# A change to a kernel

A Trainium2 kernel in raw Bass. Each change is traced through the code before it is run; then its result is given, and at the end why.

## The inputs

From the reference program:

~~~python
D_MODEL = 1024
BATCH = 1
SEQ = 1024
DEPTH = 1
HEAD_DIM = 64
N_HEADS = 8
N_KV_HEADS = 2
GQA_GROUP = N_HEADS // N_KV_HEADS
ATTN_WIDTH = N_HEADS * HEAD_DIM
KV_WIDTH = N_KV_HEADS * HEAD_DIM
POOL_WIDTH = D_MODEL // 2
POOL_WINDOWS = (2, 4, 8, 16)
N_POOL_GROUPS = len(POOL_WINDOWS)
POOL_GROUP_DIM = POOL_WIDTH // N_POOL_GROUPS
MAX_POOL_WINDOW = max(POOL_WINDOWS)
IN_WIDTH = ATTN_WIDTH + 2 * KV_WIDTH + POOL_WIDTH
MIX_WIDTH = ATTN_WIDTH + POOL_WIDTH
WINDOW = 128
BLOCK = 128
ROT_DIM = HEAD_DIM // 4
ROPE_THETA = 500000.0
D_FF = 4 * D_MODEL
N_MOD = 6
EPS = 1e-6
MAX_START = 1024
kernel_name = "hybrid_swa_sink_pool_adaln_block"
_drawn_inputs = setup_inputs
def setup_inputs(seed: int = 0) -> dict:
    key = jax.random.key(seed)
    ks = jax.random.split(key, 20)
    f32 = jnp.float32
    nrm = lambda k, shape, s: jax.random.normal(k, shape, f32) * s
    x = nrm(ks[0], (BATCH, SEQ, D_MODEL), 1.0)
    c = nrm(ks[1], (BATCH, D_MODEL), 1.0)
    start = jax.random.randint(ks[2], (BATCH, 1), 0, MAX_START, dtype=jnp.int32)
    positions = (start + jnp.arange(SEQ, dtype=jnp.int32)[None, :]).astype(jnp.int32)
    return {
        "x": x,
        "c": c,
        "positions": positions,
        "w_ada": nrm(ks[3], (DEPTH, D_MODEL, N_MOD * D_MODEL), 0.5 * D_MODEL ** -0.5),
        "b_ada": nrm(ks[4], (DEPTH, N_MOD * D_MODEL), 0.01),
        "norm1_g": 1.0 + nrm(ks[5], (DEPTH, D_MODEL), 0.05),
        "w_in": nrm(ks[6], (DEPTH, D_MODEL, IN_WIDTH), D_MODEL ** -0.5),
        "q_norm_g": 1.0 + nrm(ks[7], (DEPTH, HEAD_DIM), 0.05),
        "k_norm_g": 1.0 + nrm(ks[8], (DEPTH, HEAD_DIM), 0.05),
        "attn_sinks": nrm(ks[9], (DEPTH, N_HEADS), 0.5),
        "pool_w": nrm(ks[10], (DEPTH, N_POOL_GROUPS, POOL_GROUP_DIM, POOL_GROUP_DIM), POOL_GROUP_DIM ** -0.5),
        "pool_scale": 1.0 + nrm(ks[11], (DEPTH, POOL_WIDTH), 0.1),
        "w_o": nrm(ks[12], (DEPTH, MIX_WIDTH, D_MODEL), MIX_WIDTH ** -0.5),
        "norm2_g": 1.0 + nrm(ks[13], (DEPTH, D_MODEL), 0.05),
        "w_mlp_in": nrm(ks[14], (DEPTH, D_MODEL, D_FF), D_MODEL ** -0.5),
        "w_mlp_out": nrm(ks[15], (DEPTH, D_FF, D_MODEL), D_FF ** -0.5),
    }
def setup_inputs(seed=0):
    import zlib
    import numpy as np
    out = dict(_drawn_inputs(seed))
    spreads = {}
    factors = {'b_ada': 3.505,
     'norm1_g': 5.162,
     'q_norm_g': 8.0,
     'k_norm_g': 8.0,
     'attn_sinks': 200.0,
     'pool_scale': 2.726,
     'norm2_g': 7.256}
    for name, (base, spread) in spreads.items():
        noise = np.random.default_rng([zlib.crc32(name.encode()), seed]).standard_normal(out[name].shape)
        drawn = base * np.exp(spread * noise) if base else spread * noise
        out[name] = __import__('jax').numpy.asarray(drawn.astype(out[name].dtype))
    for name, factor in factors.items():
        out[name] = (out[name] * factor).astype(out[name].dtype)
    return out
~~~

## The kernel

This version passes the check below. Parts that the changes do not touch are left out, as marked.

~~~python
from contextlib import ExitStack
import concourse.bass as bass
import numpy as np
from concourse import mybir
P = 128
F32 = mybir.dt.float32
F32R = mybir.dt.float32r
BF16 = mybir.dt.bfloat16
I32 = mybir.dt.int32
ALU = mybir.AluOpType
ACT = mybir.ActivationFunctionType
AX_X = mybir.AxisListType.X
HEAD_DIM = 64
POOL_WINDOWS = (2, 4, 8, 16)
# ... lines 15 to 18 left out
MAX_WINDOW = max(POOL_WINDOWS)
# ... lines 20 to 33 left out
def build(nc, x, c, positions, w_ada, b_ada, norm1_g, w_in, q_norm_g, k_norm_g, attn_sinks,
# ... lines 35 to 39 left out
    PW = pool_scale.shape[1]
    AW = NH * HEAD_DIM
    KVW = (IN - AW - PW) // 2
    NKV = KVW // HEAD_DIM
    G = NH // NKV
    NP = pool_w.shape[1]
    NT = S // P
# ... lines 47 to 50 left out
    BAND = P + MAX_WINDOW
# ... lines 52 to 54 left out
    assert NT == 8 and KD == 8 and G == 4 and NKV == 2 and NP == 4 and D == 1024
# ... lines 56 to 62 left out
    with ExitStack() as ctx:
        def sem(name):
            return ctx.enter_context(nc.semaphore(name))
        def sb(name, shape, dt=F32):
            return ctx.enter_context(nc.sbuf_tensor(name, shape, dt))
        KB = 1024
        def over(name, shape, at, dt=F32):
            with ExitStack() as hold:
                if at:
                    hold.enter_context(nc.sbuf_tensor(name + "_below", [P, at // 4], F32))
                return hold.enter_context(nc.sbuf_tensor(name, shape, dt))
# ... lines 74 to 96 left out
        AT_SLOTS, AT_RAW, AT_ACC, AT_R, AT_H, AT_TOP = 0, 32 * KB, 48 * KB, 52 * KB, 132 * KB, 196 * KB
        slots = over("slots", [P, NT, D], AT_SLOTS)
        raw = over("raw", [P, RING, 1024], AT_RAW)
        acc = over("acc", [P, D], AT_ACC)
        with ExitStack() as mix_ctx:
            mix_ctx.enter_context(nc.sbuf_tensor("below_mix", [P, AT_R // 4], F32))
# ... lines 103 to 114 left out
            pr = mb("probs", [P, NKV, G, 2 * P])
            pTh = mb("pT_hi", [P, NKV, 2, G, P], F32R)
            pTl = mb("pT_lo", [P, NKV, 2, G, P], F32R)
            usb = mb("u_rows", [P, 2, PW])
            pooledT = mb("pooledT", [P, PW])
            poolw = mb("pool_w", [P, NP, P])
            band = mb("band", [P, NP, BAND])
            carry = mb("carry", [P, NP, MAX_WINDOW])
            mask = mb("mask", [P, 3 * P])
            gqk = mb("gqk", [P, 2, HEAD_DIM])
            trig = mb("trig", [P, NT, 4, HALF])
            rot = squares[:, AW + KVW:D].rearrange("p (j h a f) -> p j h a f", j=2, a=2, f=HALF)
            junk = pooledT[:, :].bitcast(BF16)
        junk_late = squares[:, 0:D // 2].bitcast(BF16)
        hT1 = over("hT_second", [P, 2, KD, P], AT_R + 123 * KB, F32R)
        woh = over("w_o_hi", [P, KD, D], AT_R, F32R)
        wol = over("w_o_lo", [P, KD, D], AT_R + 32 * KB, F32R)
        g1b = over("g1_rows", [P, D], AT_R + 64 * KB)
        mTh = over("mixT_hi", [P, KD, P], AT_R + 68 * KB, F32R)
        mTl = over("mixT_lo", [P, KD, P], AT_R + 72 * KB, F32R)
        hx = over("hx", [P, D], AT_R + 76 * KB)
        h2F = over("h2T_full", [P, NT, 2, KD, P], AT_H)
# ... lines 137 to 142 stand in the diff
        g2in = over("g2_pieces", [P, D], AT_TOP + 4 * KB)
        w1head = over("w1_head", [P, 2, 2, NK, P], AT_TOP, F32R)
        TF = over("t_sums", [P, 3, NK, HS], AT_SLOTS)
        TL = over("t_sums_lo", [P, 3, NK, HS], AT_SLOTS, F32R)
        TH = over("t_sums_hi", [P, 3, NK, HS], AT_R + 36 * KB, F32R)
        w1op = over("w1_operands", [P, 9, 2, NK, P], AT_R, F32R)
        w1sum = over("w1_sums", [P, 3, NK, P], AT_R + 68 * KB)
        actq_a = over("act_quads_a", [P, 4, HS], AT_R + 60 * KB)
        actq_b = over("act_quads_b", [P, 3, HS], AT_R + 74 * KB)
        upt = over("up_temps", [P, 4, HS], AT_SLOTS + 24 * KB)
        OPS2, RAWS2 = 7, 5
        op2_at = (AT_R, AT_R + 8 * KB, AT_R + 36 * KB, AT_R + 44 * KB, AT_R + 16 * KB, AT_R + 24 * KB, AT_R + 52 * KB)
        op2 = [over(f"down_operands{j}", [P, 2, 2, HS], at, F32R) for j, at in enumerate(op2_at)]
        raw2_at = (AT_RAW, AT_RAW + 8 * KB, AT_SLOTS, AT_SLOTS + 8 * KB, AT_SLOTS + 16 * KB)
        raw2 = [over(f"down_raw{j}", [P, 4, HS], at) for j, at in enumerate(raw2_at)]
        chain = over("w2_sums", [P, NBLK, HS], AT_H)
        yR = over("y_first", [P, 4, HS], AT_H + 32 * KB)
        yU = over("y_second", [P, 4, HS], AT_H + 40 * KB)
        xq = over("x2_quads", [P, 2, 4, HS], AT_H + 48 * KB)
        ytmp = over("y_temps", [P, 2, HS], AT_ACC)
        sb("all_places", [P, 204 * KB // 4])
        act_scr = nc.dram_tensor("act_scratch", [7, NBLK, P, HS], F32, kind="Internal").ap()
        x2_scr = nc.dram_tensor("x2_scratch", [NT, P, D], F32, kind="Internal").ap()
        psum = ctx.enter_context(nc.psum_tensor("psum", [P, 8, 512], F32))
        windows = psum[:, 1:3, 0:2 * BAND].rearrange("p b (g s) -> p b g s", s=BAND)
        def bank(j):
            return psum[:, j, :]
# ... lines 170 to 202 left out
        rows_turned = sem("rows_turned")
        cols_ready = sem("cols_ready")
        exp_c = sem("exp_c")
        angles_ready = sem("angles_ready")
        trig_ready = sem("trig_ready")
        consts_made = sem("consts_made")
        poolw_ready = sem("poolw_ready")
        posf_ready = sem("posf_ready")
        mask_ready = sem("mask_ready")
        mod_summed = sem("mod_summed")
        job_summed = sem("job_summed")
        g1_in = sem("g1_in")
        gate_hi, gate_lo = sem("gate_hi"), sem("gate_lo")
        mod_turned = sem("mod_turned")
        sc1_turned = sem("sc1_turned")
        mod_taken = sem("mod_taken")
        a1_ready = sem("a1_ready")
        wu_hi, wu_lo = sem("wu_hi"), sem("wu_lo")
        wqkv_hi, wqkv_lo = sem("wqkv_hi"), sem("wqkv_lo")
        wo_hi, wo_hi_pool = sem("wo_hi"), sem("wo_hi_pool")
        wo_lo_pool, wo_lo_dve = sem("wo_lo_pool"), sem("wo_lo_dve")
# ... lines 224 to 230 stand in the diff
        q_squared, kv_squared, qk_sums, qk_root = sem("q_squared"), sem("kv_squared"), sem("qk_sums"), sem("qk_root")
        q_gained, k_normed, qk_roped = sem("q_gained"), sem("k_normed"), sem("qk_roped")
        qk_turned, qk_hi, qk_lo = sem("qk_turned"), sem("qk_hi"), sem("qk_lo")
        v_hi, v_lo = sem("v_hi"), sem("v_lo")
        scored, max_ready, exped, den_ready, normed = (sem("scored"), sem("max_ready"), sem("exped"),
                                                       sem("den_ready"), sem("normed"))
        p_turned, pT_hi, pT_lo, pv_done, attn_kept = (sem("p_turned"), sem("pT_hi_ready"), sem("pT_lo_ready"),
                                                      sem("pv_done"), sem("attn_kept"))
        attn_added = sem("attn_added")
        mix_hi, mix_lo = sem("mix_hi"), sem("mix_lo")
        wo_used = sem("wo_used")
        x2_gated = sem("x2_gated")
        x2_ready, x2_squared, x2_root, x2_scaled = sem("x2_ready"), sem("x2_squared"), sem("x2_root"), sem("x2_scaled")
        x2_turned, h2_hi, h2_lo, h2_lo_last = sem("x2_turned"), sem("h2_hi"), sem("h2_lo"), sem("h2_lo_last")
        h2_half = [sem("h2_half0"), sem("h2_half1")]
        g2_in = sem("g2_in")
        act_relu, act_kept = sem("act_relu"), sem("act_kept")
        x2_kept = [sem("x2_kept0"), sem("x2_kept1"), sem("x2_kept2")]
        t_made, t4_made, t3_made, t_hi, t_lo = sem("t_made"), sem("t4_made"), sem("t3_made"), sem("t_hi"), sem("t_lo")
        head_hi, head_lo_pool, head_lo_dve = sem("head_hi"), sem("head_lo_pool"), sem("head_lo_dve")
        head_done, head_relu, head_kept, head_mixed = sem("head_done"), sem("head_relu"), sem("head_kept"), sem("head_mixed")
# ... lines 252 to 353 left out
        class Chain:
            def __init__(self, eng, s, base=0):
                self.eng, self.s, self.n, self.base = eng, s, 0, base
            def step(self, ins):
                ins.then_inc(self.s, 1)
                self.n += 1
            def wait(self):
                self.eng.wait_ge(self.s, self.base + self.n)
# ... lines 362 to 378 left out
        def freed(eng, n):
# ... lines 380 to 385 left out
            elif kind in adaln_jobs:
                eng.wait_ge(job_summed, KD * adaln_jobs.index(kind) + k + 1)
            elif kind == "x":
                eng.wait_ge(x2_ready, k + 1)
            elif kind == "wo":
# ... lines 391 to 422 left out
        def _(sp):
# ... lines 424 to 439 left out
            sp.dma_start(scale_row, pool_scale.to_broadcast([P, PW])).then_inc(params_in, 16)
# ... lines 441 to 488 left out
            def store_quad(b, quad):
                if quad == "A11":
                    sp.wait_ge(c11_kept, kept_count(b))
                elif quad in SQUARES:
# ... lines 493 to 525 left out
            for b in range(HEAD, NBLK):
                if b + 2 < NBLK:
                    load_w1(b + 2)
                elif b + 2 == NBLK:
# ... lines 530 to 576 left out
        def _(act):
# ... lines 578 to 603 left out
            def hi_h(t, h):
                if t >= 3:
                    act.wait_ge(kv_done, t)
                elif t == 2:
                    act.wait_ge(kv_done, 1)
                act.wait_ge(h_half[h], t + 1)
                nc.scalar.copy(hT(t)[0][:, 4 * h:4 * h + 4, :], xh[:, t % 2, 512 * h:512 * h + 512]
                               .rearrange("p (k n) -> p k n", n=P)).then_inc(h_hi, 1)
            def hi_wu(j):
                a = landed(act, ("wu", j))
                nc.scalar.copy(wih[:, 2 * j:2 * j + 2, QKV:IN], a.rearrange("p (k n) -> p k n", k=2)).then_inc(wu_hi, 1)
            def hi_wqkv(k):
                a = landed(act, ("wqkv", k))
                nc.scalar.copy(wih[:, k, 0:QKV], a[:, 0:QKV]).then_inc(wqkv_hi, 1)
# ... lines 618 to 633 left out
            def hi_pT(i, kv):
# ... lines 635 to 637 left out
                for blk in range(1 if i == 0 else 2):
                    nc.scalar.copy(pTh[:, kv, blk, :, :].rearrange("p h q -> p (h q)"), bank(4 + blk)).then_inc(pT_hi, 1)
            def keep_attn(i, kv):
                act.wait_ge(pv_done, 2 * i + kv + 1)
                o, d = attn_bank(i, kv), slice(HEAD_DIM * kv, HEAD_DIM * kv + HEAD_DIM)
                if 1 <= i and in_halves(i - 1):
                    act.wait_ge(attn_added, i)
                ins = nc.scalar.copy(slots[d, i, 0:AW], o[0:HEAD_DIM, :])
                if in_halves(i):
                    ins = nc.scalar.copy(slots[d, i + 1, 0:AW], o[HEAD_DIM:P, :])
# ... lines 648 to 663 left out
            def hi_qk(i):
# ... lines 665 to 667 left out
                for e in range(2):
                    r = slice(64 * e, 64 * e + 64)
                    nc.scalar.copy(qT[r, :, :].rearrange("p (m e) q -> p m e q", e=2)[:, :, e, :],
                                   bank(1)[r, :].rearrange("p (m q) -> p m q", q=P))
                nc.scalar.copy(kT[:, :, 0, i % 2, :],
                               psum[:, 2, 0:NKV * P].rearrange("p (g n) -> p g n", g=NKV)).then_inc(qk_hi, 1)
            def load_exp():
                nc.scalar.activation(small[:, 202:203], rx[:, 2:3], ACT.Exp, scale=0.0)
            def keep_pout(i):
                act.wait_ge(pout_done, i + 1)
                nc.scalar.copy(slots[:, i, D - PW:D], bank(7)).then_inc(pout_kept, 1)
            def hi_wo(k):
                a = landed(act, ("wo", k))
                nc.scalar.copy(woh[:, k, :], a).then_inc(wo_hi, 1)
            def hi_mix(i, h):
                if h == 0:
                    if in_halves(i):
                        act.wait_ge(attn_added, i + 1)
                    else:
                        act.wait_ge(attn_kept, 2 * i + 2)
                else:
                    act.wait_ge(pout_kept, i + 1)
                if i >= 1:
                    act.wait_ge(wo_used, 2 * (i - 1) + h + 1)
                nc.scalar.copy(mTh[:, 4 * h:4 * h + 4, :],
                               slots[:, i, 512 * h:512 * h + 512].rearrange("p (k n) -> p k n", n=P)).then_inc(mix_hi, 1)
            def keep_u(t):
# ... lines 695 to 701 stand in the diff
                    act.wait_ge(qk_sums, t)
                nc.scalar.activation(squares[:, 0:AW], bank(6), ACT.Square).then_inc(q_squared, 1)
            def square_kv(t):
                act.wait_ge(kv_done, t + 1)
                if t >= 1:
                    act.wait_ge(qk_sums, t)
                nc.scalar.activation(squares[:, AW:AW + KVW], psum[:, 3, 0:KVW], ACT.Square).then_inc(kv_squared, 1)
            def hi_v(t):
                if t >= 4:
                    act.wait_ge(pv_done, 2 * (t - 2))
                nc.scalar.copy(vv[:, t % 4, :, 0, :],
                               psum[:, 3, KVW:2 * KVW].rearrange("p (g d) -> p g d", g=NKV)).then_inc(v_hi, 1)
            def keep_pooled(t):
                act.wait_ge(band_done, t + 1)
                if t < 2:
                    act.wait_ge(x_squared, t + 3)
                nc.scalar.copy(pooledT[:, :].rearrange("p (b g s) -> p b g s", b=2, s=P),
                               windows[:, :, :, 0:P]).then_inc(pooled_kept, 1)
            def sines():
                act.wait_ge(angles_ready, 1)
                for j, at in ((1, 0), (2, 0), (0, ANG), (3, ANG)):
# ... lines 723 to 797 left out
            def hi_h2(i, h):
                act.wait_ge(h2_half[h], i + 1)
                nc.scalar.copy(h2T[:, i, 0, 4 * h:4 * h + 4, :], h2F[:, i, 1, 4 * h:4 * h + 4, :]).then_inc(h2_hi, 1)
# ... lines 801 to 807 left out
            def hi_head(b, quad):
# ... lines 809 to 811 left out
                nc.scalar.copy(head_op(b, quad)[:, 0, :, :], w1_quad(b, quad)).then_inc(head_hi, 1)
            def hi_t(x):
# ... lines 814 to 817 left out
                nc.scalar.copy(TH[:, x, :, :], TF[:, x, :, :]).then_inc(t_hi, 1)
            def hi_t3():
                act.wait_ge(t3_made, 1)
                nc.scalar.copy(h2T[:, NK:NT, 0, 0:NK, :], h2F[:, NK:NT, 1, 0:NK, :]).then_inc(t_hi, 1)
# ... lines 822 to 870 left out
            def hi_w1(b, name):
# ... lines 872 to 877 left out
                elif quad in ("A11", "A12"):
# ... lines 879 to 888 left out
                nc.scalar.copy(w1op[:, w1_slot(b, name), 0, :, :], w1_quad(b, quad)).then_inc(w1_hi, 1)
            def keep_first(b):
# ... lines 891 to 895 left out
                nc.scalar.copy(upt[:, 0, :], bank(4 * (b % 2))).then_inc(first_kept, 1)
# ... lines 897 to 908 left out
            def hi_gate_second():
                act.wait_ge(job_summed, 32)
                nc.scalar.copy(g2_hi[:, :], acc[:, :]).then_inc(gate_hi, 1)
# ... lines 912 to 918 left out
            def hi_step(n):
# ... lines 920 to 927 left out
                if step_name(n) == "P7":
                    nc.scalar.copy(o[:, 0, 0, :], r[:, 0, :])
                    nc.scalar.copy(o[:, 0, 1, :], chain[:, n % NBLK, :]).then_inc(op2_hi, 1)
                else:
                    nc.scalar.copy(o[:, 0, :, :], r[:, 0:2, :]).then_inc(op2_hi, 1)
# ... lines 933 to 971 left out
            for b in range(HEAD, NBLK):
                last = b + 1 == NBLK
                for n, name in enumerate(UP_NEXT):
# ... lines 975 to 991 left out
                    elif n not in (1, 6):
                        hi_step((0, 0, 1, 2, 3, 4)[n])
            square_quad(NBLK - 1, "A21")
            for n in range(5, STEPS):
                hi_step(n)
                if n == NBLK + 4:
                    for j in range(4):
                        act.wait_ge(tile_done, 4 * (NBLK - 1) + j + 1)
                        nc.scalar.copy(yR[:, j, :], bank(j)).then_inc(y_first, 1)
        @block.vector
        def _(dve):
# ... lines 1003 to 1007 left out
            own_d.wait()
            own_d.step(v.reciprocal(ctmp, ctmp))
            own_d.wait()
            own_d.step(v.tensor_tensor(silu, cin, ctmp, ALU.mult))
            own_d.wait()
# ... lines 1013 to 1019 left out
            def angles():
# ... lines 1021 to 1027 left out
                own_d.wait()
                own_d.step(v.tensor_scalar(a1_, a0, float(1 / (2 * np.pi)), ROUND_MAGIC, ALU.mult, ALU.add))
                own_d.wait()
                own_d.step(v.tensor_scalar(a2_, a1_, -ROUND_MAGIC, None, ALU.add))
                own_d.wait()
                for part in (TWO_PI_1, TWO_PI_2, TWO_PI_3):
                    own_d.step(v.scalar_tensor_tensor(out=a0, in0=a2_, scalar=-part, in1=a0, op0=ALU.mult, op1=ALU.add))
                    own_d.wait()
                own_d.step(v.tensor_scalar(a0, a0, PI_LIMIT, -PI_LIMIT, ALU.min, ALU.max))
                own_d.wait()
                own_d.step(v.tensor_scalar(a3, a0, -1.0, None, ALU.mult))
                own_d.wait()
                own_d.step(v.tensor_tensor(a3, a3, a0, ALU.max))
                own_d.wait()
                v.tensor_scalar(a1_, a3, -1.0, float(np.pi / 2), ALU.mult, ALU.add).then_inc(angles_ready, 1)
            for n in range(2 * KD):
# ... lines 1044 to 1047 left out
                elif n < 2 * KD - 1:
                    add_piece(acc_sc, ("sc1", n - KD), n - KD, mod_summed)
                else:
                    a = landed(dve, ("sc1", KD - 1))
                    for h in range(2):
                        cut = slice(512 * h, 512 * h + 512)
                        v.scalar_tensor_tensor(out=acc_sc[:, cut], in0=a[:, cut], scalar=silu[:, KD - 1:KD],
                                               in1=acc_sc[:, cut], op0=ALU.mult, op1=ALU.add).then_inc(mod_summed, 1)
# ... lines 1056 to 1067 left out
            def scale_1(h):
                c4 = slice(4 * h, 4 * h + 4)
# ... lines 1070 to 1074 left out
                own_d.wait()
# ... lines 1076 to 1122 left out
            def maxes(i, kv):
                dve.wait_ge(scored, 2 * i + kv + 1)
                w = P if i == 0 else 2 * P
                g = slice(kv * G, kv * G + G)
# ... lines 1127 to 1129 left out
                elif kv == 0:
# ... lines 1131 to 1136 left out
                own_d.wait()
                own_d.step(v.scalar_tensor_tensor(out=mr[:, g], in0=mx[:, g], scalar=-1.0, in1=rq(i)[:, g],
                                                  op0=ALU.mult, op1=ALU.mult))
                own_d.wait()
                own_d.step(v.tensor_tensor(negm[:, g], mr[:, g], nsink[:, g], ALU.min))
                own_d.wait()
                v.tensor_tensor(earg[:, g], sink[:, g], negm[:, g], ALU.add).then_inc(max_ready, 1)
            def dens(i, kv):
                g = slice(kv * G, kv * G + G)
                dve.wait_ge(exped, 2 * i + kv + 1)
                own_d.step(v.tensor_tensor(den[:, g], den[:, g], es[:, g], ALU.add))
                own_d.wait()
# ... lines 1149 to 1151 left out
            def lo_qk(i):
                dve.wait_ge(qk_hi, i + 1)
                for e in range(2):
                    r = slice(64 * e, 64 * e + 64)
                    hi, lo = (qT[rows_, :, :].rearrange("p (m e) q -> p m e q", e=2)[:, :, e, :]
                              for rows_ in (r, slice(64 - 64 * e, 128 - 64 * e)))
# ... lines 1158 to 1164 left out
            def lo_mix(i, h):
                dve.wait_ge(mix_hi, 2 * i + h + 1)
                v.tensor_tensor(mTl[:, 4 * h:4 * h + 4, :],
                                slots[:, i, 512 * h:512 * h + 512].rearrange("p (k n) -> p k n", n=P),
                                mTh[:, 4 * h:4 * h + 4, :].bitcast(F32), ALU.subtract).then_inc(mix_lo, 1)
            def add_carry(t):
                dve.wait_ge(pooled_kept, t + 1)
                c4 = carry[:, :, :].rearrange("p (b g) s -> p b g s", b=2)
                if t >= 1:
                    head = pooledT[:, :].rearrange("p (b g s) -> p b g s", b=2, s=P)[:, :, :, 0:MAX_WINDOW]
                    dve.wait_ge(carry_kept, t)
                    v.tensor_tensor(head, head, c4, ALU.add).then_inc(carry_added, 1)
                    dve.wait_ge(carry_added, t)
                v.tensor_copy(c4, windows[:, :, :, P:BAND]).then_inc(carry_kept, 1)
            def add_job_pieces(pieces):
                for n in pieces:
                    if n >= 1:
                        dve.wait_ge(job_summed, n)
                    if n in (8, 16):
                        dve.wait_ge(mod_turned, n // 8 + 1)
                    add_piece(acc[:, :], (adaln_jobs[n // 8], n % 8), n % 8, job_summed)
# ... lines 1186 to 1191 stand in the diff
                v.tensor_reduce(ssq, squares[:, 0:AW + KVW]
                                .rearrange("p (h d) -> p h d", d=HEAD_DIM), AX_X, ALU.add).then_inc(qk_sums, 1)
            def gain_q(t):
                dve.wait_ge(q_squared, t + 1)
                if t >= 1:
                    dve.wait_ge(qk_turned, t)
                v.tensor_tensor(qkn[:, 0:NH, :], bank(6).rearrange("p (h d) -> p h d", d=HEAD_DIM),
                                bcast(gqk[:, 0, :], 1, NH), ALU.mult).then_inc(q_gained, 1)
            def norm_k(t):
                dve.wait_ge(v_hi, t + 1)
                dve.wait_ge(qk_root, t + 1)
                for e in range(NKV):
                    ins = v.scalar_tensor_tensor(out=qkn[:, NH + 2 * e:NH + 2 * e + 2, :],
                                                 in0=bcast(psum[:, 3, HEAD_DIM * e:HEAD_DIM * (e + 1)], 1, 2),
                                                 scalar=rq(t)[:, NH + e:NH + e + 1], in1=bcast(gqk[:, 1, :], 1, 2),
                                                 op0=ALU.mult, op1=ALU.mult)
                ins.then_inc(k_normed, 1)
                v.tensor_tensor(vv[:, t % 4, :, 1, :],
                                psum[:, 3, KVW:2 * KVW].rearrange("p (g d) -> p g d", g=NKV),
                                vv[:, t % 4, :, 0, :].bitcast(F32), ALU.subtract).then_inc(v_lo, 1)
            def lo_gate_first():
                dve.wait_ge(gate_hi, 1)
                v.tensor_tensor(acc_lo[:, :], acc[:, :], g1_hi[:, :].bitcast(F32), ALU.subtract).then_inc(gate_lo, 1)
            dve.wait_ge(params_in, 16 * 5)
            own_d.step(v.tensor_scalar(nsink, sink, -1.0, None, ALU.mult))
            v.tensor_tensor(poolw[:, :, :].rearrange("p g d -> p (g d)"),
                            poolw[:, :, :].rearrange("p g d -> p (g d)"), scale_row, ALU.mult).then_inc(poolw_ready, 1)
            own_d.step(v.tensor_scalar(gqk[:, 0, :], gqk[:, 0, :], SCALE, None, ALU.mult))
            own_d.wait()
            gain_q(0)
            sum_qk(0)
            angles()
            norm_k(0)
            make_h(2, 0)
            make_h(2, 1)
# ... lines 1227 to 1232 stand in the diff
            lo_qk(0)
            norm_k(1)
            add_job_pieces(late_pieces[1])
            add_carry(1)
            for t in range(2, NT):
                maxes(t - 2, 0)
                if t in (3, 5):
                    dst, m = (b2, SH2) if t == 3 else (a2, SC2)
                    dve.wait_ge(mod_turned, t // 2 + 1)
                    v.tensor_reduce(dst, banks(1).rearrange("p (k n) -> p k n", n=P), AX_X, ALU.add).then_inc(mod_taken, 1)
                    dve.wait_ge(mod_taken, t // 2 + 1)
                    own_d.step(v.tensor_tensor(dst, dst, cols[:, 8 * m:8 * m + 8], ALU.add))
                    own_d.wait()
                    if t == 5:
                        own_d.step(v.scalar_tensor_tensor(out=a2, in0=a2, scalar=1.0, in1=cols[:, 56:64],
                                                          op0=ALU.add, op1=ALU.mult))
                        own_d.wait()
                add_job_pieces(first_pieces[t])
                if t == 2:
                    maxes(0, 1)
                    dens(0, 0)
                    make_h(3, 0)
                    make_h(3, 1)
                    dens(0, 1)
                    add_job_pieces(late_pieces[2])
                else:
                    dens(t - 2, 0)
                    add_job_pieces(between_pieces[t])
                    maxes(t - 2, 1)
                    add_job_pieces(late_pieces[t][:1])
                    lo_qk(t - 1)
                    dens(t - 2, 1)
                    add_job_pieces(late_pieces[t][1:])
                    if t == NT - 1:
# ... lines 1267 to 1272 stand in the diff
                    lo_pT(0, 1)
                gain_q(t)
                if 3 <= t and t + 1 < NT:
                    make_h(t + 1, 1)
                sum_qk(t)
                if t == NT - 1:
                    lo_wo(0)
                if t > 2:
                    lo_pT(t - 2, 1)
                if t + 1 < NT:
                    lo_h(t + 1, 0)
                add_carry(t)
                if t == NT - 1:
                    lo_mix(0, 0)
                if t == 2:
                    lo_h(3, 1)
                norm_k(t)
                if 3 <= t and t + 1 < NT:
                    lo_h(t + 1, 1)
                if t + 1 == NT:
                    lo_wo(1)
# ... lines 1294 to 1357 left out
            def sum_pair(j):
# ... lines 1359 to 1364 left out
                at = slice(j * P, (j + 1) * P)
                b12, b22 = h2F[:, NK + j, 1, 0:NK, :], h2F[:, NK + j, 1, NK:KD, :]
                own_d.step(v.tensor_tensor(TF[:, 0, :, at], b12, f32(h2T[:, j, 0, 0:NK, :]), ALU.subtract))
                own_d.wait()
# ... lines 1369 to 1373 left out
            def sum_fourth():
# ... lines 1375 to 1379 left out
                own_d.wait()
                v.tensor_tensor(t4, t4, f32(h2T[:, 0:NK, 1, NK:KD, :]), ALU.subtract).then_inc(t4_made, 1)
            def sum_third():
# ... lines 1383 to 1385 left out
                own_d.wait()
# ... lines 1387 to 1498 left out
            def sum_step(n):
# ... lines 1500 to 1506 left out
                if name == "P6":
                    dve.wait_ge(up_done, 7 * kept_count(NBLK - 1))
                    own_d.step(v.tensor_tensor(chain[:, f, :], r[:, 1, :], r[:, 2, :], ALU.subtract))
                    own_d.wait()
                    v.tensor_tensor(r[:, 1, :], chain[:, f, :], r[:, 3, :], ALU.add).then_inc(w2_summed, 1)
                elif name == "P5":
                    v.tensor_tensor(r[:, 1, :], r[:, 1, :], r[:, 2, :], ALU.subtract).then_inc(w2_summed, 1)
                else:
                    own_d.step(v.tensor_tensor(r[:, 1, :], r[:, 1, :], chain[:, f, :], ALU.add))
                    own_d.wait()
# ... lines 1517 to 1527 left out
            def gather(n, j):
# ... lines 1529 to 1534 left out
                elif name == "P2":
# ... lines 1536 to 1539 left out
                elif name == "P7":
                    v.tensor_tensor(yR[:, j, :], o, yR[:, j, :], ALU.add).then_inc(y_mixed, 1)
                elif name == "P5":
# ... lines 1543 to 1550 left out
                elif name == "P4":
# ... lines 1552 to 1577 left out
        def _(pool):
            own_p = Chain(pool, own["pool"])
            g = nc.gpsimd
            own_p.step(g.memset(ident[:, :], 0.0))
            own_p.wait()
            g.affine_select(out=ident[:, :], in_=ident[:, :], compare_op=ALU.not_equal, fill=1.0, base=0,
                            pattern=[[-1, P]], channel_multiplier=1).then_inc(ident_made, 1)
            own_p.step(g.memset(mhalf, -0.5))
            pool.wait_ge(ident_made, 2)
            own_p.step(g.memset(mask[:, 0:2 * P], 0.0))
            own_p.wait()
            own_p.step(g.affine_select(out=mask[:, 0:P], in_=mask[:, 0:P], compare_op=ALU.is_gt, fill=MASKED, base=0,
                                       pattern=[[1, P]], channel_multiplier=-1))
            own_p.step(g.affine_select(out=mask[:, P:2 * P], in_=mask[:, P:2 * P], compare_op=ALU.is_ge, fill=MASKED, base=0,
                                       pattern=[[-1, P]], channel_multiplier=1))
            own_p.wait()
            g.tensor_copy(mask[:, 2 * P:3 * P], mask[:, 0:P]).then_inc(mask_ready, 1)
            def band_of(i, cut, base):
                w, n = POOL_WINDOWS[i], cut.shape[1]
                own_p.step(g.affine_select(out=cut, in_=cut, compare_op=ALU.is_ge, fill=0.0, base=base,
                                           pattern=[[1, n]], channel_multiplier=-1))
                own_p.wait()
                own_p.step(g.affine_select(out=cut, in_=cut, compare_op=ALU.is_ge, fill=0.0, base=w - 1 - base,
                                           pattern=[[-1, n]], channel_multiplier=1))
                own_p.wait()
            def less_token(i, n):
                return g.tensor_tensor(band[:, i, 0:n], band[:, i, 0:n], ident[:, 0:n], ALU.subtract)
            def root(dst, src, n, done):
                own_p.step(g.tensor_scalar(dst, src, 1.0 / n, EPS, ALU.mult, ALU.add))
                own_p.wait()
                g.tensor_tensor(dst, dst, mhalf[:, 0:dst.shape[1]], ALU.pow).then_inc(done, 1)
            own_p.step(g.memset(band[:, :, P:BAND], 0.0))
            for i, w in enumerate(POOL_WINDOWS):
                own_p.step(g.memset(band[:, i, 0:P], 1.0 / w))
            own_p.wait()
            for i, w in enumerate(POOL_WINDOWS):
                if i == NP - 1:
                    pool.wait_ge(x_squared, 2)
                    root(rx[:, 0:2], ssx[:, 0:2], D, x_root)
                for s in range(w - 1):
                    own_p.step(g.memset(band[:, i, s:s + 1], float(np.float32(1.0) / np.float32(s + 1))))
                own_p.wait()
                band_of(i, band[:, i, 0:P], 0)
                own_p.step(less_token(i, P))
                own_p.wait()
                own_p.step(g.memset(band[:, i, P:BAND], 1.0 / w))
                own_p.wait()
                band_of(i, band[:, i, P:BAND], P)
            own_p.step(g.tensor_copy(small[:, 200:201], small[:, 164:165]))
            pool.wait_ge(own["pool"], own_p.n)
            g.tensor_copy(small[:, 201:202], small[:, 164:165]).then_inc(consts_made, 1)
            def normalise_last(i, kv):
                pool.wait_ge(den_ready, 2 * i + kv + 1)
                r = slice(kv * G, kv * G + G)
# ... lines 1632 to 1650 left out
            for t in range(NT):
                if t == 1:
                    root_x(3)
                elif 3 <= t and t + 1 < NT:
# ... lines 1655 to 1665 left out
                if t >= 1:
                    pool.wait_ge(k_normed, t)
                root(rq(t), ssq, HEAD_DIM, qk_root)
                if t == 0:
                    pool.wait_ge(params_in, 16 * 5)
                pool.wait_ge(k_normed, t + 1)
                if t == 0:
                    pool.wait_ge(trig_ready, 4)
                part = qkn[:, :, 0:ROT_DIM].rearrange("p h (a f) -> p h a f", a=2)
                for j in range(2):
                    own_p.step(g.tensor_tensor(rot[:, j, :, :, :], part, bcast(trig[:, t, 2 * j:2 * j + 2, :], 1, NHD),
                                               ALU.mult))
                own_p.wait()
                own_p.step(g.tensor_tensor(part[:, :, 0, :], rot[:, 0, :, 0, :], rot[:, 0, :, 1, :], ALU.subtract))
                g.tensor_tensor(part[:, :, 1, :], rot[:, 1, :, 0, :], rot[:, 1, :, 1, :], ALU.add).then_inc(qk_roped, 1)
                if t == 0:
                    pool.wait_ge(band_done, 1)
                    for i, w in enumerate(POOL_WINDOWS):
                        own_p.step(g.memset(band[:, i, 0:w], 1.0 / w))
                        own_p.wait()
                        band_of(i, band[:, i, 0:w], 0)
# ... lines 1687 to 1693 stand in the diff
            def lo_h2(i, h):
                pool.wait_ge(h2_hi, 2 * i + h + 1)
                if i >= NK:
                    pool.wait_ge(t_made, 2 * (i - NK) + 2)
                g.tensor_tensor(h2T[:, i, 1, 4 * h:4 * h + 4, :], h2F[:, i, 1, 4 * h:4 * h + 4, :],
                                h2T[:, i, 0, 4 * h:4 * h + 4, :].bitcast(F32), ALU.subtract).then_inc(h2_lo, 1)
            normalise_last(NT - 2, 0)
            wo_lo_made(pool, 5)
            lo_wo(6)
            normalise_last(NT - 2, 1)
            root_x2(0)
            normalise_last(NT - 1, 0)
            lo_h2(0, 0)
            normalise_last(NT - 1, 1)
            lo_h2(0, 1)
            root_x2(1)
            lo_h2(1, 0)
            root_x2(2)
            lo_h2(1, 1)
            def sum_w1(b):
                for j in range(2):
# ... lines 1715 to 1764 left out
        def _(pe):
            mm = nc.tensor.matmul
            def tr(o, i, rows_=P):
                return nc.tensor.transpose(o, i, ident[0:rows_, 0:rows_])
            def three(o, wh, wl, ah, al, first, last, adds=False):
                mm(o, wh, ah, start=first, stop=False, skip_group_check=adds)
                mm(o, wh, al, start=False, stop=False, skip_group_check=adds)
                return mm(o, wl, ah, start=False, stop=last, skip_group_check=adds)
# ... lines 1773 to 1777 left out
            def keep_clock(n, at):
                for _ in range(n):
                    mm(psum[:, at, 0:P], ident[:, :], ident[:, :], start=True, stop=True)
            def column_sum(o, sums, k):
                return mm(o, sums[:, k * P:(k + 1) * P], ones[:, 0:1].bitcast(F32), start=True, stop=True)
# ... lines 1783 to 1801 left out
            def attend(i, kv):
# ... lines 1803 to 1805 left out
                for blk in range(blocks):
# ... lines 1807 to 1809 left out
                    if in_halves(i):
                        v2 = vv[:, s, kv, :, :].rearrange("p h d -> p (h d)")
                        mm(o, v2, hi, start=blk == 0, stop=False)
                        pe.wait_ge(pT_lo, p_blocks(i, kv, blk))
                        ins = mm(o, v2, lo, start=False, stop=blk == blocks - 1)
                        continue
                    mm(o, vv[:, s, kv, 0, :], hi, start=blk == 0, stop=False)
                    mm(o, vv[:, s, kv, 1, :], hi, start=False, stop=False)
                    pe.wait_ge(pT_lo, p_blocks(i, kv, blk))
                    ins = mm(o, vv[:, s, kv, 0, :], lo, start=False, stop=blk == blocks - 1)
                ins.then_inc(pv_done, 1)
            def score(i, kv):
                if kv:
                    pe.wait_ge(max_ready, 2 * i + 1)
                elif i >= 1:
                    pe.wait_ge(pT_lo, p_blocks(i - 1, 1))
                else:
                    pe.wait_ge(h_half[1], 3)
                for h in range(G):
                    w = P if i == 0 else 2 * P
                    o = psum[:, 4 + h // 2, (h % 2) * 256:(h % 2) * 256 + w]
                    for a in range(2):
                        if i == 0:
                            k_ = kT[:, kv, a, 0, :]
                        else:
                            k_ = kT[:, kv, a, :, :].rearrange("p b n -> p (b n)")
# ... lines 1836 to 1843 stand in the diff
                for half in range(2):
                    ks = range(NK * half, NK * half + NK)
                    pe.wait_ge(h_hi, 2 * t + half + 1)
                    for k in ks:
                        mm(bank(0), h[:, k, :], wih[:, k, QKV:IN], start=k == 0, stop=False)
                        mm(bank(0), h[:, k, :], wil[:, k, QKV:IN], start=False, stop=False)
                    pe.wait_ge(h_lo, 2 * t + half + 1)
                    for k in ks:
                        ins = mm(bank(0), l[:, k, :], wih[:, k, QKV:IN], start=False, stop=k == KD - 1)
                ins.then_inc(u_done, 1)
            def pool_out(i):
                if i == 0:
                    pe.wait_ge(poolw_ready, 1)
                if i == 0:
                    pe.wait_ge(pooled_kept, 1)
                else:
                    pe.wait_ge(carry_added, i)
                    pe.wait_ge(pout_kept, i)
                if i >= 2:
                    pe.wait_ge(attn_kept, 2 * (i - 2) + 1)
                for j in range(NP):
                    ins = mm(psum[:, 7, j * P:(j + 1) * P], poolw[:, j, :], pooledT[:, j * P:(j + 1) * P],
                             start=True, stop=True)
                ins.then_inc(pout_done, 1)
            def turn_qk(i):
                pe.wait_ge(qk_roped, i + 1)
                pe.wait_ge(carry_kept, i + 1)
                for m in range(NH // 2):
                    tr(bank(1)[:, m * P:(m + 1) * P], qkn[:, 2 * m:2 * m + 2, :].rearrange("p h d -> p (h d)"))
                for e in range(NKV):
                    ins = tr(psum[:, 2, e * P:(e + 1) * P], qkn[:, NH + 2 * e:NH + 2 * e + 2, :].rearrange("p h d -> p (h d)"))
                ins.then_inc(qk_turned, 1)
            def pool_windows(t):
                pe.wait_ge(u_kept, t + 1)
                if t < 2:
                    pe.wait_ge(consts_made, t + 1)
                if t in (1, 2):
                    pe.wait_ge(qk_lo, t)
                elif t + 1 < NT:
                    pe.wait_ge(h_half[0], t + 2)
# ... lines 1884 to 1892 stand in the diff
            pe.wait_ge(posf_ready, 1)
            tr(psum[:, 4, 0:72], rows[0:72, :], 72).then_inc(rows_turned, 1)
            pe.wait_ge(mod_summed, KD)
            for k in range(KD):
                ins = column_sum(psum[:, k // 4, k % 4:k % 4 + 1], acc, k)
            ins.then_inc(mod_turned, 1)
            turn_x(0)
            pe.wait_ge(cols_ready, 1)
            turn_x(1)
            keep_clock(3, 2)
            for n, fill in ((13, 4), (14, 4), (15, 2)):
                pe.wait_ge(mod_summed, n)
                keep_clock(fill, 2)
            for h in range(2):
                pe.wait_ge(mod_summed, 2 * KD + h)
                for k in range(4):
                    ins = column_sum(psum[:, 2 + h, k:k + 1], acc_sc, 4 * h + k)
                ins.then_inc(sc1_turned, 1)
            pe.wait_ge(mod_taken, 1)
            keep_clock(4, 0)
            def hi_hi(o, k, a, b):
                return mm(o, hT(0)[0][:, k, :], wih[:, k, a:b], start=k == 0, stop=False)
            def lo_hi(o, k, a, b):
                return mm(o, hT(0)[1][:, k, :], wih[:, k, a:b], start=False, stop=False)
            def hi_lo(o, k, a, b):
                return mm(o, hT(0)[0][:, k, :], wil[:, k, a:b], start=False, stop=k == KD - 1)
            def project_u_first():
# ... lines 1920 to 1951 left out
                ins.then_inc(u_done, 1)
# ... lines 1953 to 1981 left out
            for t in range(2, NT):
# ... lines 1983 to 1988 left out
                else:
                    pe.wait_ge(carry_kept, 2)
                    turn_x(3)
                score(t - 2, 1)
                if t in (3, 5):
                    pe.wait_ge(mod_taken, t // 2 + 1)
                if t >= 3:
                    turn_qk(t - 1)
                pe.wait_ge(q_gained, t)
                project(bank(6), 0, AW, t).then_inc(q_done, 1)
                if t == 2:
                    for h in range(2):
                        pe.wait_ge(h_half[h], 4)
                    turn_qk(1)
                elif t + 1 < NT:
                    pe.wait_ge(qk_lo, t)
                    turn_x(t + 1)
                turn_p(t - 2, 0)
                pe.wait_ge(v_lo, t)
                project(psum[:, 3, 0:2 * KVW], AW, QKV, t).then_inc(kv_done, 1)
                turn_p(t - 2, 1)
# ... lines 2010 to 2016 stand in the diff
                pe.wait_ge(qk_lo, t)
                score(t - 1, 0)
                if t + 1 < NT:
                    pool_out(t)
            def project_out(i, k):
                pair = 1 if i % 2 else 6
                if k == 0:
                    if i >= 2:
                        pe.wait_ge(x2_gated, i - 1)
                    elif i == 1:
                        pe.wait_ge(mod_taken, 4)
                    else:
                        pe.wait_ge(q_gained, NT)
                        pe.wait_ge(pout_kept, NT)
                if i == 0:
                    wo_lo_made(pe, k)
                if k % 4 == 0:
                    pe.wait_ge(mix_lo, 2 * i + k // 4 + 1)
                for n in range(2):
                    ins = three(bank(pair + n), mTh[:, k, :], mTl[:, k, :], woh[:, k, 512 * n:512 * n + 512],
                                wol[:, k, 512 * n:512 * n + 512], k == 0, k == KD - 1)
# ... lines 2038 to 2042 left out
            def turn_x2(i, h):
# ... lines 2044 to 2047 left out
                elif h == 1:
                    pe.wait_ge(pT_lo, p_blocks(NT - 1, 1))
                    pe.wait_ge(h2_half[1], i)
                elif i >= 1:
# ... lines 2052 to 2060 left out
            def gate_rows(pair):
                pe.wait_ge(gate_lo, 1)
                for n in range(2):
                    mm(bank(pair + n), ones[:, :], g1_hi[:, 512 * n:512 * n + 512], start=True, stop=False)
                    ins = mm(bank(pair + n), ones[:, :], acc_lo[:, 512 * n:512 * n + 512], start=False, stop=True)
# ... lines 2066 to 2116 left out
            def up_product(b, name):
# ... lines 2118 to 2122 left out
                elif name == "P7":
                    pe.wait_ge(up_mixed, mix_count(b, "U2"))
                elif name == "P3":
                    pe.wait_ge(up_mixed, mix_count(b, "C22"))
                elif b < HEAD + 2:
                    pe.wait_ge(head_relu, max(n + 1 for n, out_ in enumerate(HEAD_OUT) if HEAD_BANK[out_] == o))
                elif name == "P1":
# ... lines 2130 to 2154 left out
            early, late = slice(0, NK), slice(NK, NT)
# ... lines 2156 to 2180 left out
            for b in range(HEAD, NBLK):
                for name in UP_NEXT:
                    up_product(b, name)
                    n = b - HEAD - KD - 2
                    if n in (0, 1) and name == "P6":
# ... lines 2186 to 2188 left out
                        mm(bank(at), ones[:, :], g2_hi[:, HS * n:HS * n + HS], start=True, stop=False)
                        mm(bank(at), ones[:, :], acc_lo[:, HS * n:HS * n + HS], start=False, stop=True).then_inc(mod_turned, 1)
            def down_tile(n, j):
# ... lines 2192 to 2196 left out
                if f == 0:
# ... lines 2198 to 2200 left out
                    elif name == "P6":
                        pe.wait_ge(up_mixed, mix_count(NBLK - 1, "S4"))
                        pe.wait_ge(c11_relu, kept_count(NBLK - 1))
                    elif name == "P2":
# ... lines 2205 to 2207 left out
                cut = slice(j * P, (j + 1) * P)
                three(bank(first + j), o[:, 0, 0, cut], o[:, 1, 0, cut], o[:, 0, 1, :], o[:, 1, 1, :],
# ... lines 2210 to 2238 left out
~~~

## The check

Each version is built for the chip and then run in the instruction-level simulator with its race detector on. The run must end, and the outputs must be finite and agree with the reference within bounds. A version can fail by a data race, a semaphore race, a deadlock, NaN or inf, wrong values, a read of memory that it has not written, or a refusal by the build. The simulator fills memory that was never written with NaN and refuses most reads of bytes that still belong to an earlier tile.

## Change 1, to the kernel above

~~~diff
--- before.py
+++ after.py
@@ -137,6 +137,9 @@
         h2T = over("h2T", [P, NT, 2, KD, P], AT_H, F32R)
         junk2 = hx[:, 0:D // 2].bitcast(BF16)
         g2b = over("g2_rows", [P, D], AT_TOP)
+        u_low = [over(f"u_low{j}", [P, PW], AT_SLOTS + (NT - 2 + j) * 4 * KB, F32R) for j in range(2)]
+        u_high = over("u_high", [P, 2, PW], AT_R + 139 * KB, F32R)
+        band_exact = over("band_exact", [P, NP, BAND], AT_R + 147 * KB, F32R)
         acc_lo = over("acc_lo", [P, D], AT_ACC, F32R)
         g1_hi = over("g1_hi", [P, D], AT_R + 80 * KB, F32R)
         g2_hi = over("g2_hi", [P, D], AT_TOP, F32R)
@@ -224,7 +227,7 @@
         x_squared, x_root, x_scaled = sem("x_squared"), sem("x_root"), sem("x_scaled")
         x_turned = sem("x_turned")
         h_half, h_hi, h_lo = [sem("h_half0"), sem("h_half1")], sem("h_hi"), sem("h_lo")
-        u_done, u_kept = sem("u_done"), sem("u_kept")
+        u_done, u_kept, u_lo = sem("u_done"), sem("u_kept"), sem("u_lo")
         band_done, pooled_kept, pout_done, pout_kept = sem("band_done"), sem("pooled_kept"), sem("pout_done"), sem("pout_kept")
         carry_added, carry_kept = sem("carry_added"), sem("carry_kept")
         q_done, kv_done = sem("q_done"), sem("kv_done")
@@ -695,7 +698,7 @@
                 act.wait_ge(u_done, t + 1)
                 if t >= 2:
                     act.wait_ge(band_done, t - 1)
-                nc.scalar.copy(usb[:, t % 2, :], bank(0)).then_inc(u_kept, 1)
+                nc.scalar.copy((usb if t == 0 else u_high)[:, t % 2, :], bank(0)).then_inc(u_kept, 1)
             def square_q(t):
                 act.wait_ge(q_done, t + 1)
                 if t >= 1:
@@ -1186,6 +1189,11 @@
             first_pieces = ([], [], (5,), (8,), (12, 13), (16,), (18, 19), (22,))
             between_pieces = ([], [], [], (9,), (14,), (17,), (20,), (23,))
             late_pieces = ((0, 1, 2, 3), (4,), (6, 7), (10, 11), (15,), [], (21,), [])
+            def lo_u(t):
+                dve.wait_ge(u_kept, t + 1)
+                if t >= 3:
+                    dve.wait_ge(band_done, t - 1)
+                v.tensor_tensor(u_low[t % 2][:, :], bank(0), u_high[:, t % 2, :].bitcast(F32), ALU.subtract).then_inc(u_lo, 1)
             def sum_qk(t):
                 dve.wait_ge(q_squared, t + 1)
                 dve.wait_ge(kv_squared, t + 1)
@@ -1227,6 +1235,7 @@
             add_carry(0)
             lo_h(2, 0)
             lo_h(2, 1)
+            lo_u(1)
             add_job_pieces(late_pieces[0])
             gain_q(1)
             sum_qk(1)
@@ -1267,6 +1276,7 @@
                         lo_gate_first()
                 if 3 <= t and t + 1 < NT:
                     make_h(t + 1, 0)
+                lo_u(t)
                 lo_pT(t - 2, 0)
                 if t == 2:
                     lo_qk(1)
@@ -1687,7 +1697,9 @@
                         if i + 1 < NP:
                             own_p.step(less_token(i, w))
                             own_p.wait()
-                    less_token(NP - 1, POOL_WINDOWS[-1]).then_inc(consts_made, 1)
+                    own_p.step(less_token(NP - 1, POOL_WINDOWS[-1]))
+                    own_p.wait()
+                    g.tensor_copy(band_exact[:, :, :], band[:, :, :]).then_inc(consts_made, 1)
             def root_x2(i):
                 pool.wait_ge(x2_squared, i + 1)
                 root(r2[:, i:i + 1], ss2[:, i:i + 1], D, x2_root)
@@ -1836,8 +1848,10 @@
                         ins = mm(o, qT[:, kv * G + h, :], k_, start=a == 0, stop=a == 1)
                 ins.then_inc(scored, 1)
             def project_u(t):
-                if t >= 1:
-                    pe.wait_ge(u_kept, t)
+                if t == 1:
+                    pe.wait_ge(u_kept, 1)
+                elif t >= 2:
+                    pe.wait_ge(u_lo, t - 1)
                 if t >= 3:
                     pe.wait_ge(attn_kept, 2 * (t - 2))
                 h, l = hT(t)
@@ -1884,9 +1898,16 @@
                     pe.wait_ge(h_half[1], t + 2)
                 else:
                     pe.wait_ge(qk_lo, t)
+                if t >= 1:
+                    pe.wait_ge(u_lo, t)
                 for j in range(NP):
-                    ins = mm(windows[:, j // 2, j % 2, :], usb[:, t % 2, j * P:(j + 1) * P], band[:, j, :],
-                             start=True, stop=True)
+                    cut = slice(j * P, (j + 1) * P)
+                    if t == 0:
+                        ins = mm(windows[:, j // 2, j % 2, :], usb[:, 0, cut], band[:, j, :], start=True, stop=True)
+                    else:
+                        exact = band_exact[:, j, :]
+                        mm(windows[:, j // 2, j % 2, :], u_high[:, t % 2, cut], exact, start=True, stop=False)
+                        ins = mm(windows[:, j // 2, j % 2, :], u_low[t % 2][:, cut], exact, start=False, stop=True)
                 ins.then_inc(band_done, 1)
             pe.wait_ge(ident_made, 2)
             pe.wait_ge(rows_in, 16 * 4)
@@ -2010,7 +2031,7 @@
                 pe.wait_ge(pout_kept, t)
                 attend(t - 2, 0)
                 pool_windows(t)
-                pe.wait_ge(u_kept, t + 1)
+                pe.wait_ge(u_lo, t)
                 attend(t - 2, 1)
                 if t == NT - 1:
                     pool_out(t)
~~~

### Trace

1. The hunks in order.
- Allocation adds `u_low[j]`, F32R [128, 512], 2 KiB each, at (6+j)·4 KiB = 24 and 28 KiB. It adds `u_high`, 4 KiB, at 52+139 = 191 KiB, and `band_exact`, 4·144·4 = 2304 B, at 199 KiB.
- The semaphore `u_lo` is new.
- `keep_u` (ACT) writes `usb` for t = 0 and `u_high[:, t % 2]` otherwise.
- `lo_u` (DVE) is new: bank 0 minus `u_high` goes into `u_low[t % 2]`.
- `lo_u(1)` sits before `gain_q(1)`, and `lo_u(t)` sits before `lo_pT(t - 2, 0)`.
- The pool engine makes its last `less_token` an own step, then copies `band` to `band_exact`.
- `project_u` waits on `u_lo` from t = 2.
- `pool_windows` gains a `u_lo` wait and a two-product form.
- The wait before `attend(t - 2, 1)` becomes `u_lo >= t`.

2. Legality of operands. `u_high` is written as F32R by an ACT copy, `u_low` as F32R by DVE, and `band_exact` as F32R by a pool copy. Both operands of each new matmul are F32R, with 128 stationary columns and 144 moving columns. `lo_u` takes one PSUM input and one SBUF input, within the Trainium skill's PSUM page limit of one PSUM tensor input. The pool copy touches SBUF only. All are legal.

3. Does rounding the band lose value? After tile 0 the pool engine refills `band[:, i, 0:w]` with 1/w, w in (2, 4, 8, 16), and subtracts the identity. Entries are 1/w, 1/w − 1 or 0, such as −15/16, which need few mantissa bits. The inexact 1/(s+1) entries belong to the first tile, which keeps `usb` and plain `band`. High plus low carries u almost in full. Numerically this closes.

4. Is `band_exact` complete when read? `own_p.step(less_token(NP - 1, ...))` then `own_p.wait()` precedes the copy. The earlier band writes were waited on likewise. The copy takes the second `consts_made` increment, and `pool_windows(1)` waits `consts_made >= 2`. The overwrite of `band` itself waits `band_done >= 1`, so tile 0 has read it. Later tiles follow on the same PE stream. `own_p.n` grows by one together with its increment, so later own waits stay exact. Closed.

5. `u_lo` counts. `lo_u(1)` gives 1 and `lo_u(t)` gives t, so tile 7 ends at 7. `pool_windows(1)` waits 1, `pool_windows(4)` waits 4, `pool_windows(7)` waits 7. `project_u(2)` waits 1, meaning bank 0 of tile 1 has been read by both ACT and DVE, since `lo_u` itself waits `u_kept >= t + 1`. `project_u(7)` waits 6. `attend(t - 2, 1)` waits t, so bank 0 is drained whether or not it is the attention bank. A single engine increments this semaphore, so no wait is ambiguous.

6. Buffer reuse. `keep_u(3)` writes `u_high[:, 1]` after `band_done >= 2`, which is `pool_windows(1)`. That call had waited `u_lo >= 1`, so the DVE reader is also done. `keep_u(2)` writes half 0, never written before under this name. `lo_u(3)` writes `u_low[1]` after `band_done >= 2`, and `lo_u(7)` after `band_done >= 6`, which is `pool_windows(5)`. `lo_u(2)` is the first writer of `u_low[0]`, so lacking that wait harms nothing. Closed.

7. PSUM groups. Each window gets `start=True, stop=False` then `start=False, stop=True`, over the same 144 columns. The next window in the bank starts only after that pair ends. Its start clears the bank's bits but not the data, by the Trainium skill's PSUM page, and the finished window needs no further addition. Closed.

8. Can the new waits close a cycle? At t = 4 DVE runs `maxes`, `dens(2, 0)`, `maxes(2, 1)`, `lo_qk(3)`, `dens(2, 1)`, `make_h(5, 0)`, then `lo_u(4)`. On PE, `turn_x(5)` needs `qk_lo >= 4`, supplied by that `lo_qk(3)`. `pool_windows(4)` needs `h_half[0] >= 6`, from `make_h(5, 0)`, also before `lo_u(4)`. The `attend(2, 0)` before `pool_windows(4)` needs `lo_pT(2, 0)`, directly behind `lo_u(4)`. `lo_u(4)` needs `keep_u(4)`, whose `band_done >= 3` belongs to the previous trip. The call of `project_u(t)` is not printed, nor is the ACT order of `keep_u` against `hi_pT`. No printed edge makes `keep_u(t)` depend on a DVE item behind `lo_u(t)`.

9. The first trip. `lo_u(1)` follows `add_carry(0)`, `lo_h(2, 0)` and `lo_h(2, 1)`. `pool_windows(1)` already waits `qk_lo >= 1`, from `lo_qk(0)`, placed after `lo_u(1)`. The added PE wait is therefore weaker than the one present. The position of `project_u(1)` is left out; nothing printed puts it behind `gain_q(1)`.

10. Does `u_low` collide with mixed rows? `u_low[0]` covers `slots[:, 6, 0:512]`. Its earliest printed later writer is `keep_attn(6, ...)`, through `slots[d, i, 0:AW]`. That waits on `pv_done` of `attend(6, ...)`, issued on PE after `pool_windows(7)`. `u_low[1]` covers `slots[:, 7, 0:512]`, at earliest written after `attend(7, ...)`, which follows `pool_windows(7)`. Matmuls complete in program order by the Trainium skill's TensorE page. `keep_pout` writes only columns 512 to 1023. Any earlier holder of slots 6 and 7 is in left-out lines.

11. Does `u_high` collide? It spans 191 to 195 KiB, inside tile 7 of `h2F` (188 to 196 KiB). That tile is written from the second normalisation, whose transposes follow `pool_windows(7)` on PE. `hT1` spans 175 to 183 KiB and is clear of it. The addresses of other mixing-phase buffers around 183 to 199 KiB are not printed.

12. Does `band_exact` collide? It spans 199 to 201.25 KiB, over the end of `g2b` (196 to 200), the start of `g2in` (200 to 204) and `w1head`. `hi_gate_second` waits `job_summed >= 32`, while the mixing pieces stop at 23, so the second-gate work is late. `w1head` belongs to the MLP. The DMA that fills `g2in` is issued in left-out lines, so its first wait cannot be confirmed.

13. Weighing. Counts, buffer turns, rounding and accumulation groups all close. The riskiest new accesses are the overlaid bytes, above all `u_low[1]` from tile 1 in slot 7 and `band_exact` under `g2in`. The printed later writers of slot 7 are closed by the PE order of `attend(7, ...)` after `pool_windows(7)`, while the earlier holders are unseen. The forecast is a pass, with a data race over reused bytes as the main alternative.

Verdict before the run: it passes the check (chance of passing: 66 in 100).

### Result

The version passed the check.

## Why change 1 passed

A near version read memory that it had not written, or went out of bounds:

~~~text
RuntimeError: Attempt to read data for sbuf tensor band_exact (id: 64) accessed memory that's potentially conflicting with
  - band (line 104, 
~~~

From that version to this one:

~~~diff
--- before.py
+++ after.py
@@ -1698,5 +1698,7 @@
                             own_p.step(less_token(i, w))
                             own_p.wait()
-                    less_token(NP - 1, POOL_WINDOWS[-1]).then_inc(consts_made, 1)
+                    own_p.step(less_token(NP - 1, POOL_WINDOWS[-1]))
+                    own_p.wait()
+                    g.tensor_copy(band_exact[:, :, :], band[:, :, :]).then_inc(consts_made, 1)
             def root_x2(i):
                 pool.wait_ge(x2_squared, i + 1)
~~~

The most fragile access is `exact = band_exact[:, j, :]`, read by `pool_windows` from tile 1. The name `band_exact` is allocated with `over`, which places a new tensor on bytes another may hold. The message names `band` as the conflicting tensor, so the two overlap. That they start at the same byte is likely but not shown, as `band`'s address is not printed: `usb`, `pooledT` and `poolw`, listed before `band`, take 4 + 2 + 2 KiB, the same 8 KiB that separate `u_high` from `band_exact`.

The near version ended with `less_token(NP - 1, POOL_WINDOWS[-1]).then_inc(consts_made, 1)`. No printed line there wrote `band_exact`, so its first read met bytes the checker still gave to `band`. The passing version makes the subtraction an own step, waits for it, then runs `g.tensor_copy(band_exact[:, :, :], band[:, :, :]).then_inc(consts_made, 1)`. The copy writes all 4 x 144 columns under the new name as F32R.

Order holds at both ends. `pool.wait_ge(band_done, 1)` puts the rewrite after tile 0's last read of `band`. `pe.wait_ge(consts_made, t + 1)` asks for 2 at tile 1, and the copy supplies it. Later tiles use only `band_exact`.

The deciding rule comes from the task's check and the message: most reads of bytes belonging to an earlier tile are refused under another name before the bytes are written under it. What the near version would do on a chip is not run.

The trace in hindsight. The forecast was right. Step 4 decided it: the copy comes after the completed subtraction and before the second `consts_made`. The owner of the bytes was missed: step 12 lists `g2b`, `g2in` and `w1head`, never `band`, which the message names. Step 8 is false in "whose `band_done >= 3` belongs to the previous trip": count 3 comes from `pool_windows(2)`, in trip 2, two trips before trip 4. Step 8 also leaves out the `h_half[1]` wait of `pool_windows(4)`, supplied after `lo_u(4)`; `lo_u(4)` does not need that product, so nothing cycles. Steps 8 to 12 rested partly on left-out lines: the call of `project_u`, the ACT order, earlier holders of slots 6 and 7, and the `g2in` load. The pass settles these for the simulator only.

To carry over. When a change reads existing bytes through a new overlaid tensor name of another dtype, find the instruction that writes the full range under that name, and check it is ordered after the old name's last read and before the new name's first.
